# A change to a kernel

A Trainium2 kernel in raw Bass. Each change is traced through the code before it is run; then its result is given, and at the end why.

## The inputs

From the reference program:

~~~python
D_MODEL = 1024
BATCH = 1
SEQ = 256
DEPTH = 1
MIX_WIDTH = D_MODEL
DN_HEADS = 4
DN_HEAD_DIM = MIX_WIDTH // 2 // DN_HEADS
DN_WIDTH = DN_HEADS * DN_HEAD_DIM
CONV_WIDTH = 4
CHUNK = 64
POOL_WINDOWS = (2, 4, 8, 16)
POOL_GROUPS = len(POOL_WINDOWS)
POOL_WIDTH = MIX_WIDTH - DN_WIDTH
POOL_GROUP_DIM = POOL_WIDTH // POOL_GROUPS
IN_WIDTH = 4 * DN_WIDTH + 2 * DN_HEADS + POOL_WIDTH
PEER_HEADS = 8
N_KEYS = 128
N_EXPERTS = N_KEYS * N_KEYS
PEER_QUERY_DIM = 256
PEER_HALF = PEER_QUERY_DIM // 2
PEER_TOPK = 16
PEER_TOKEN_BLOCK = 128
EPS = 1e-6
PLE_DIM = 256
MOBA_HEADS = 8
MOBA_HEAD_DIM = D_MODEL // 16
MOBA_WIDTH = MOBA_HEADS * MOBA_HEAD_DIM
MOBA_BLOCK = 256
MOBA_TOPK = 3
MOBA_Q_CHUNK = 64
RET_HEADS = 4
RET_HEAD_DIM = D_MODEL // 8
RET_WIDTH = RET_HEADS * RET_HEAD_DIM
RET_CHUNK = 256
MIX_WIDTH_2 = MOBA_WIDTH + RET_WIDTH
IN_PROJ_WIDTH = 3 * MOBA_WIDTH + 4 * RET_WIDTH
SEQ_PAD_MULTIPLE = 256
D_FF = 2816
CONV_WIDTH_2 = 3
RMS_EPS = 1e-6
GN_EPS = 1e-5
def setup_inputs(seed=0):
    out = dict(first_inputs(seed))
    for name, value in second_inputs(seed + 1).items():
        if name != "x":
            out[name + "_2"] = value
    return out
def setup_inputs(seed=0):
    import zlib
    import numpy as np
    out = dict(_drawn_inputs(seed))
    spreads = {}
    factors = {'dn_norm_w': 3.133,
     'attn_norm_2': 3.216,
     'ret_norm_2': 7.194,
     'ffn_norm_2': 11.895,
     'conv_b_2': 31.267,
     'ple_norm_2': 200.0,
     'final_norm_2': 23.887,
     'p_2': 8.0,
     'w_ple_2': 8.0,
     'w_ple_gate_2': 8.0}
    for name, (base, spread) in spreads.items():
        noise = np.random.default_rng([zlib.crc32(name.encode()), seed]).standard_normal(out[name].shape)
        drawn = base * np.exp(spread * noise) if base else spread * noise
        out[name] = __import__('jax').numpy.asarray(drawn.astype(out[name].dtype))
    for name, factor in factors.items():
        out[name] = (out[name] * factor).astype(out[name].dtype)
    return out
~~~

## The kernel

This version passes the check below. Parts that the changes do not touch are left out, as marked.

~~~python
import concourse.bass as bass
from concourse import mybir
from contextlib import ExitStack
import numpy as np
F32 = mybir.dt.float32
F32R = mybir.dt.float32r
F16 = mybir.dt.float16
U32 = mybir.dt.uint32
ALU = mybir.AluOpType
ACT = mybir.ActivationFunctionType
AX = mybir.AxisListType
P = 128
# ... lines 13 to 17 left out
DH = 4
NI = TB * DH
# ... lines 20 to 23 left out
EPS = 1e-6
# ... lines 25 to 67 left out
SEMS = """ba_row ba_sb gw_hi gw_lo scale_ok r_norm rt_ps ident_in qk_rn
qk_bc o_rn o_bc k_used tt_ok attn_ready x_in vec_in c1_in gate_w_in row_in wpool_in keys_in c2_in ple_in
out_done dve_step ones_ready w_hi w_lo w_used raw0 raw1 src_hi operand
evac conv_done silu_done qk_sq qk_ss qk_ms qk_sqrt qk_norm ba gate_in gate_sig gate_e gate_l gate_ea
# ... lines 72 to 77 left out
def program(nc, x_tok, vecs, wts, c1, gate_w, rows, w_pool, keys, c2, ple_t, nrows, out):
    ctx = ExitStack()
    with ctx:
# ... lines 81 to 97 left out
        ones = place("ones", [P])
# ... lines 99 to 167 left out
        AmT2 = place("AmT2", [NI, P], at=b)
# ... lines 169 to 174 left out
        I8 = [NI, P]
# ... lines 176 to 199 left out
        col = {}
        c = 0
        for n, w in (("ba", 16), ("beta", 8), ("nbeta", 8), ("t1", 8), ("t2", 8), ("e", 8), ("l", 8), ("ea", 4),
                     ("g", 8), ("gc", 8), ("egc", 4), ("bg", 4), ("kd", 4),
                     ("qk_ms", 16), ("qk_r", 8), ("o_ms", 8), ("o_r", 8)):
            col[n] = tok[:, c:c + w]
# ... lines 206 to 242 left out
        ps = ctx.enter_context(nc.psum_tensor("ps", [P, 8, 512], F32))
        flat = ps[:, :, :].rearrange("p b n -> p (b n)")
        def bank(b0, n, base=0):
            return flat[:, b0 * 512 + base:b0 * 512 + base + n]
        def late(b0, n, base=0):
            return bank((0, 1, 6, 7, 2, 3, 4, 5)[b0], n, base)
# ... lines 249 to 314 left out
        def _(pl):
# ... lines 316 to 336 left out
            def scatter(tb, h, k):
                if k == 0 and h:
                    pl.wait_ge(scat[tb], 16 * TOPK * h)
                pl.indirect_dma_start(
                    out=dense, out_offset=bass.IndirectOffsetOnAxis(ap=spot[:, tb, h, k:k + 1], axis=0),
                    in_=gate[:, tb, h, k:k + 1], in_offset=None, compute_op=ALU.add).then_inc(scat[tb], 16)
# ... lines 343 to 388 left out
        def gemm_tile(pe, j, dst, content=None):
            for n in range(KT):
# ... lines 391 to 393 left out
                m = products(dst, *w_k(j, k), ahi[:, k, :], alo[:, k, :], n == 0, n == KT - 1)
# ... lines 395 to 405 left out
            return buf[:, 2 * q:2 * q + 2, :]
        def along_row(dst, col_):
            return nc.tensor.matmul(dst, col_.to_broadcast([P, P]), ident[:, :], start=True, stop=True)
        def operand_act(act, n, src, q):
            if n:
                act.wait_ge(s["w_used"], USED_BEFORE[n])
            nc.scalar.activation(pair(ahi, q), pair(src, q), ACT.Copy).then_inc(s["src_hi"], 1)
        def operand_dve(dve, n, src, q):
            dve.wait_ge(s["src_hi"], 4 * n + q + 1)
            q = QUARTERS[q] if n == 1 else q
            nc.vector.tensor_tensor(pair(alo, q), pair(src, q), pair(ahi, q).bitcast(F32), ALU.subtract)\
              .then_inc(s["operand"], 1)
        def proj_bank(u):
            return bank((0, 1, 4, 5)[u % 4] if u < 12 else u % 2, T)
        def turned_at(n, k):
            return bank(TURN_BANK[n][k // 2], T, base=k % 2 * T)
        def turned_act(act, n, q, weight):
            act.wait_ge(s["turned"], TURNED[n] + q + 1)
            if n:
                act.wait_ge(s["w_used"], USED_BEFORE[n])
            for k in (2 * q, 2 * q + 1):
                m = nc.scalar.activation(ahi[:, k, :], turned_at(n, k), ACT.Copy, scale=weight(k))
            m.then_inc(s["src_hi"], 1)
        def turned_dve(dve, n, q, weight):
            dve.wait_ge(s["src_hi"], 4 * n + q + 1)
            for k in (2 * q, 2 * q + 1):
                m = nc.vector.scalar_tensor_tensor(alo[:, k, :], turned_at(n, k), weight(k), ahi[:, k, :].bitcast(F32),
                                                   ALU.mult, ALU.subtract)
            m.then_inc(s["operand"], 1)
        mix_weight = lambda k: vcol("norm_mix", k)
        peer_weight = lambda k: vcol("norm_ffn", k)
        mid_weight = lambda k: wm[:, k:k + 1]
        ffn_weight = lambda k: vcol("ffn_norm", k)
        ple_weight = lambda k: vcol("ple_norm", k)
        def of(buf, c):
            return buf[:, c * DH:(c + 1) * DH, :]
        i4 = lambda b0, n=NI: bank(b0, n * P).rearrange("p (i n) -> p i n", n=P)
        @block.tensor
        def _(pe):
            tm = nc.tensor.matmul
            def turn(n, src, q, tbs=range(TB)):
                for k in (2 * q, 2 * q + 1):
                    for tb in tbs:
                        m = nc.tensor.transpose(bank(TURN_BANK[n][q], P, base=k % 2 * T + tb * P),
                                                src[:, tb, k * P:(k + 1) * P], ident[:, :])
                return m
            def token_rows(b4, j, xh, xl, halves=range(4), first=False, last=False):
                for b0 in halves:
                    c = slice(b0 % 2 * 512, (b0 % 2 + 1) * 512)
# ... lines 455 to 477 stand in the diff
                    pe.wait_ge(s["evac"], u - (3 if u < 12 else 1))
                gemm_tile(pe, u % RING, proj_bank(u), 0 if u == 0 else None)
                if u == 1:
                    pe.wait_ge(s["gw_lo"], 1)
                    for k in range(KT):
                        m = products(bank(3, T, base=T)[0:8, :], gw_hi[:, k, :], gw_lo[:, k, :], ahi[:, k, :],
                                     alo[:, k, :], k == 0, k == KT - 1)
                    m.then_inc(s["ba_row"], 1)
                if u == 2:
                    pe.wait_ge(s["ba_sb"], 1)
                    for n in range(TB):
                        m = nc.tensor.transpose(bank(3, 8, base=8 * n), ba[0:8, n * P:(n + 1) * P], ident[0:8, 0:8])
                    m.then_inc(s["ba"], 1)
                if u == 7:
                    pe.wait_ge(s["c1_in"], 16)
                    pe.wait_ge(s["g_ready"], 1)
                    for n in range(TB):
                        tm(bank(3, DH, base=16 + DH * n), U1, col["g"][:, n * DH:(n + 1) * DH], start=True, stop=True)
                    for i in range(NI):
                        m = tm(i4(6)[:, i, :], gbc[:, i, :], U1, start=True, stop=True)
                    m.then_inc(s["gb"], 1)
# ... lines 499 to 504 stand in the diff
                                   sq[:, kind * DH + h, n * P:(n + 1) * P], ones[:, 0:1], start=True, stop=True)
                    m.then_inc(s["qk_ss"], 1)
                if u == 12:
                    pe.wait_ge(s["gexp"], 1)
                    pe.wait_ge(s["qk_rn"], 1)
                    for i in range(NI):
                        m = along_row(bank(6, P, base=i * P), col["qk_r"][:, i:i + 1])
                    m.then_inc(s["qk_bc"], 1)
                if u == 13:
                    pe.wait_ge(s["qk_norm"], 1)
                    for n in range(TB):
                        for h in range(DH):
                            kc = qkv[:, h, n * P:(n + 1) * P]
                            m = tm(i4(4)[:, n * DH + h, :], kc, kc, start=True, stop=True)
                    m.then_inc(s["kk"], 1)
                    for n in range(TB):
                        for h in range(DH):
                            m = nc.tensor.transpose(i4(2)[:, n * DH + h, :], qkv[:, h, n * P:(n + 1) * P], ident[:, :])
                    m.then_inc(s["kvt"], 1)
                if u == 14:
                    pe.wait_ge(s["silu_done"], 2)
                    for n in range(TB):
                        for h in range(DH):
                            m = tm(i4(6)[:, n * DH + h, :], qkv[:, h, n * P:(n + 1) * P],
                                   qkv[:, DH + h, n * P:(n + 1) * P], start=True, stop=True)
                    m.then_inc(s["qkt"], 1)
                if u == 16:
                    pe.wait_ge(s["An_ready"], 1)
                    for i in range(NI):
                        m = nc.tensor.transpose(i4(4)[:, i, :], An[:, i, :], ident[:, :])
                    m.then_inc(s["AnT"], 1)
                if u == 17:
                    pe.wait_ge(s["attn_ready"], 1)
                    pe.wait_ge(s["silu_done"], 3)
                    for n in range(TB):
                        for h in range(DH):
                            m = nc.tensor.transpose(i4(6)[:, n * DH + h, :], qkv[:, 2 * DH + h, n * P:(n + 1) * P],
                                                    ident[:, :])
                    m.then_inc(s["kvt"], 1)
            pe.wait_ge(s["k_used"], 1)
            for l in range(1, 7):
                for c in range(TB):
                    pe.wait_ge(s["amt"], 2 * l - 1 + c)
                    for i in range(c * DH, (c + 1) * DH):
                        m = tm(i4(2)[:, i, :], AmT[l % 2][:, i, :], Tm[:, i, :], start=True, stop=True)
                    m.then_inc(s["U"], 1)
                for c in range(TB):
                    pe.wait_ge(s["U_sb"], 2 * l - 1 + c)
                    pe.wait_ge(s["tt_ok"], 2 * l - 1 + c)
                    if l == 1:
                        pe.wait_ge(s["kv_ready"], 1)
                    if l < 6:
                        for i in range(c * DH, (c + 1) * DH):
                            m = tm(i4(4)[:, i, :], TT[:, i, :], Us[:, i, :], start=True, stop=True)
                    for i in range(c * DH, (c + 1) * DH):
                        m = tm(i4(6)[:, i, :], Us[:, i, :], TT[:, i, :], start=True, stop=True)
                    m.then_inc(s["Tp"], 1)
            pe.wait_ge(s["tt_ok"], 13)
            for i in range(DH):
                m = tm(i4(2)[:, i, :], TT[:, i, :], vb[:, i, :], start=True, stop=True)
            m.then_inc(s["w_ps"], 1)
            pe.wait_ge(s["tt_ok"], 14)
            for h in range(DH):
                m = tm(i4(4)[:, h, :], kbg[:, h, :], TT[:, DH + h, :], start=True, stop=True)
            m.then_inc(s["kcd_ps"], 1)
            for i in range(DH, NI):
                m = tm(i4(2)[:, i, :], TT[:, i, :], vb[:, i, :], start=True, stop=True)
            m.then_inc(s["w_ps"], 1)
            pe.wait_ge(s["w_sb"], 1)
            for h in range(DH):
                m = tm(i4(5)[:, h, :], kdec[:, h, :], Wv[:, h, :], start=True, stop=True)
            m.then_inc(s["s1_ps"], 1)
            def pooling(*groups):
                for g in groups:
                    m = tm(bank(0, T, base=g * T), wp[:, g, :], pa[:, g, PAD:], start=True, stop=True)
                m.then_inc(s["pool_ps"], 1)
            pe.wait_ge(s["wpool_in"], 16)
            pe.wait_ge(s["pooled"], 1)
            pe.wait_ge(s["evac"], N_PROJ1)
            pooling(0, 1)
            pe.wait_ge(s["kcd_sb"], 1)
            pe.wait_ge(s["s1_sb"], 1)
            for h in range(DH):
                m = tm(i4(4)[:, h, :], kcdT[:, h, :], S1[:, h, :], start=True, stop=True)
            m.then_inc(s["vn_ps"], 1)
            for h in range(DH):
                tm(bank(6, P, base=h * T), Wv[:, h, :], attnT[:, h, :], start=True, stop=True)
            pe.wait_ge(s["vn_sb"], 1)
            for h in range(DH):
                o = bank(6, P, base=h * T + P)
                tm(o, S1[:, h, :], qd[:, h, :], start=True, stop=False)
                tm(o, Wv[:, DH + h, :], attnT[:, DH + h, :], start=False, stop=True).then_inc(s["o_ps"], 1)
            pooling(2, 3)
            pe.wait_ge(s["w_sb"], 2)
            for h in range(DH):
                if h % 2 == 0:
                    pe.wait_ge(s["o_sq"], h // 2 + 1)
                for n in range(TB):
                    m = tm(bank(2, 1, base=h * TB + n), sq[:, h, n * P:(n + 1) * P], ones[:, 0:1],
                           start=True, stop=True)
            m.then_inc(s["o_ss"], 1)
            pe.wait_ge(s["w_lo"], W_OUT1 + 1)
            pe.wait_ge(s["operand"], 4 + 1)
            token_rows(4, 0, ahi[:, 4, :], alo[:, 4, :], (1, 2, 3), first=True)
            pe.wait_ge(s["o_rn"], 1)
            pe.wait_ge(s["mix_pool"], 2)
            for i in range(NI):
                m = along_row(bank(0, P, base=i * P), col["o_r"][:, i:i + 1])
                if i % 4 == 3:
                    m.then_inc(s["o_bc"], 1)
            token_rows(4, 0, ahi[:, 4, :], alo[:, 4, :], (0,), first=True).then_inc(s["w_used"], 1)
            for n in range(1, KT - 2):
                k = (n + 4) % KT
                pe.wait_ge(s["w_lo"], W_OUT1 + n + 1)
                pe.wait_ge(s["operand"], 4 + n // 2 + 1)
                token_rows(4, n % RING, ahi[:, k, :], alo[:, k, :]).then_inc(s["w_used"], 1)
            pe.wait_ge(s["w_lo"], W_QUERY)
            pe.wait_ge(s["operand"], 8)
            for b0 in range(4):
                for n in (KT - 2, KT - 1):
                    m = token_rows(4, n % RING, ahi[:, n - 4, :], alo[:, n - 4, :], (b0,))
# ... lines 626 to 635 stand in the diff
            pe.wait_ge(s["yd"], 5)
            for q in range(2, 4):
                turn(2, h32_t, q, (1,)).then_inc(s["turned"], 1)
            pe.wait_ge(s["keys_in"], 16)
            def scores(slot, key):
                for tb in range(TB):
                    m = tm(late(2 + slot % 2, P, base=tb * P), qs[:, slot, tb * P:(tb + 1) * P], key,
                           start=True, stop=True)
                m.then_inc(s["sc_ps"], 1)
            for j in range(4):
                pe.wait_ge(s["w_lo"], W_QUERY + j + 1)
                pe.wait_ge(s["evac"], N_PROJ1 + j - 1)
                gemm_tile(pe, j, late(j % 2, T), 2 if j == 0 else None)
                if j >= 1:
                    pe.wait_ge(s["evac"], N_PROJ1 + j)
                    if j >= 3:
                        pe.wait_ge(s["scores"], j - 2)
                    scores(j - 1, kk[:, j - 1, :])
            with pe.Fori(1, N_QUERY // 4) as i:
                for j in range(4):
                    pe.wait_ge(s["w_lo"], i * 4 + (W_QUERY + j + 1))
                    pe.wait_ge(s["evac"], i * 4 + (N_PROJ1 + j - 1))
                    gemm_tile(pe, j, late(j % 2, T))
                    pe.wait_ge(s["evac"], i * 4 + (N_PROJ1 + j))
                    pe.wait_ge(s["scores"], i * 4 + (j - 2))
                    scores((j - 1) % 4, kk[:, bass.ds(i * 4 + (j - 1), 1), :].rearrange("p a n -> p (a n)"))
            pe.wait_ge(s["evac"], N_PROJ1 + N_QUERY)
            pe.wait_ge(s["scores"], N_QUERY - 2)
            scores(3, kk[:, N_QUERY - 1, :])
            def hidden(j, r):
                gemm_tile(pe, j, late(r, T))
            for n in range(4):
                pe.wait_ge(s["w_lo"], W_EXP + n + 1)
                if n >= 2:
                    pe.wait_ge(s["scores"], N_QUERY - 3 + n)
                hidden(n, n)
            with pe.Fori(1, CHOSEN_AT // 4) as i:
                for n in range(4):
                    pe.wait_ge(s["w_lo"], i * 4 + (W_EXP + n + 1))
                    pe.wait_ge(s["gelu"], i * 4 + (n - 3))
                    hidden(n, n)
            for n in range(CHOSEN_AT, GROUPS_AT):
                pe.wait_ge(s["w_lo"], W_EXP + n + 1)
                pe.wait_ge(s["gelu"], n - (3 if n < CHOSEN_AT + 2 else 1))
                hidden(n % 4, n % 2)
                if n == CHOSEN_AT:
                    pe.wait_ge(s["pick"], NH)
                    pe.wait_ge(s["gelu"], CHOSEN_AT)
                    for q in range(3):
                        picks = (key[:, 0, 1], key[:, 1, 1], gate[:, 1])[q].rearrange("p h k -> p (h k)")
                        m = nc.tensor.transpose(late(2, P, base=q * P), picks, ident[:, :])
                    m.then_inc(s["idxT"], 1)
            def gate_group(j):
                for t in range(GT):
                    for part in range(2):
                        m = tm(late(2 + j, SPLIT, base=t * SPLIT), oh2[:, j, :, t], oh1[:, j, part, :, t],
# ... lines 692 to 757 left out
            def att_scores(h):
# ... lines 759 to 762 left out
                tm(late(2 + h % 2, P), qk2[rows_, jt, 0:P], qk2[rows_, 4 + jt, 0:P], start=True, stop=True)
                tm(late(2 + h % 2, T, base=P), qk2[rows_, jt, P:T], qk2[rows_, 4 + jt, 0:T], start=True, stop=True)\
# ... lines 765 to 773 left out
            def att_out(h):
# ... lines 775 to 780 left out
                tm(o[:, 0:P], vh(0), pT[:, h % 2, 0:P], start=True, stop=True)
                tm(o[:, P:T], vh(0), pT[:, h % 2, P:2 * P], start=True, stop=False)
                tm(o[:, P:T], vh(1), pT[:, h % 2, 2 * P:3 * P], start=False, stop=True).then_inc(s["ao_ps"], 1)
            def ret_scores(r):
# ... lines 785 to 788 left out
                tm(late(2 + r % 2, T), qk2[:, 12 + r, 0:P], qk2[:, 8 + r, 0:T], start=True, stop=True)
                tm(late(2 + r % 2, P, base=T), qk2[:, 12 + r, P:T], qk2[:, 8 + r, P:T], start=True, stop=True)\
# ... lines 791 to 805 left out
            for r in range(RH):
# ... lines 807 to 809 left out
                tm(o(0), rS[:, r, 0:P], vr(0), start=True, stop=True)
                tm(o(1), rS[:, r, P:T], vr(0), start=True, stop=False)
                tm(o(1), rS[:, r, T:T + P], vr(1), start=False, stop=True).then_inc(s["ro_ps"], 1)
            pe.wait_ge(s["ao_sb"], MH)
            pe.wait_ge(s["pt_sb"], MH)
            for b0 in range(4):
                tm(late(4 + b0, 512), ident[:, :], half_row(xt, b0), start=True, stop=False, skip_group_check=True)
# ... lines 817 to 917 left out
        def _(act):
# ... lines 919 to 921 left out
            def row_root(i, tb, c, bias):
                A(root[:, i, tb:tb + 1], ss[:, i, c:c + 1], ACT.Sqrt, scale=1.0 / D, bias=bias).then_inc(s["t_root"], 1)
            act.wait_ge(s["ones_ready"], 1)
            A(warm[:, 0:1], ones[:, 0:1], ACT.Sqrt)
            act.wait_ge(s["x_in"], 16)
            row_squares(0, 0, xt[:, 0, :], sq_t[:, 0, :])
            act.wait_ge(s["t_sq"], 1)
            row_root(0, 0, 0, eps)
            act.wait_ge(s["x_in1"], 16)
            row_squares(0, 2, half_row(xt, 3), half_row(sq_t, 3))
            act.wait_ge(s["t_r"], 1)
            A(half_row(h32_t, 0), half_row(xt, 0), ACT.Copy, scale=r_col[:, 0, 0:1]).then_inc(s["ya"], 1)
            act.wait_ge(s["t_sq"], 2)
            act.wait_ge(s["t_pre"], 1)
            row_root(0, 1, 2, pre[:, 0, 0:1])
            split_hi(act, 0, 0)
            act.wait_ge(s["vec_in"], 16)
            for q in range(4):
                turned_act(act, 0, q, mix_weight)
            for u in range(1, LEAD):
                split_hi(act, u, u % 4)
            def hi_for(u):
                split_hi(act, u + LEAD, (u + LEAD) % 4)
            act.wait_ge(s["gate_w_in"], 16)
            A(gw_hi[:, :, :], gw[:, :, :], ACT.Copy).then_inc(s["gw_hi"], 1)
            for u in range(N_PROJ1):
                hi_for(u)
                act.wait_ge(s["w_used"], u + 1)
                if u < 12:
                    A(qkv[:, u, :], proj_bank(u), ACT.Copy, scale=vcol("conv", 3 * 12 + u))
                    A(qraw[:, u, 3:], proj_bank(u), ACT.Copy).then_inc(s["evac"], 1)
                elif u < 16:
                    A(zs[:, u - 12, :], bank(u % 2, T), ACT.Silu).then_inc(s["evac"], 1)
                else:
                    A(pp[:, u - 16, PAD:], bank(u % 2, T), ACT.Copy).then_inc(s["evac"], 1)
                if u == 3:
                    act.wait_ge(s["gate_in"], 1)
                    A(col["beta"].rearrange("p (n h) -> p n h", n=TB),
                      col["ba"].rearrange("p (n c) -> p n c", n=TB)[:, :, 0:4], ACT.Sigmoid).then_inc(s["gate_sig"], 1)
                    act.wait_ge(s["gate_in"], 2)
                    A(col["e"], col["t2"], ACT.Exp, scale=-1.0).then_inc(s["gate_e"], 1)
                    act.wait_ge(s["row_in"], 16)
                    A(col["ea"], row[:, 4:8], ACT.Exp).then_inc(s["gate_ea"], 1)
                    act.wait_ge(s["gate_e"], 1)
                    A(col["l"], col["e"], ACT.Ln, bias=1.0).then_inc(s["gate_l"], 1)
                if u in (6, 9):
                    kind = (u - 6) // 3
                    half = qkv[:, kind * DH:(kind + 1) * DH, :]
                    act.wait_ge(s["conv_done"], (kind + 1) * DH)
                    A(half, half, ACT.Silu).then_inc(s["silu_done"], 1)
# ... lines 972 to 986 stand in the diff
                if u == 17:
                    act.wait_ge(s["AnT"], 1)
                    A(AnT[:, :, :], i4(4), ACT.Copy).then_inc(s["AnT_sb"], 1)
            for l in range(1, 7):
                for c in range(TB):
                    act.wait_ge(s["U"], 2 * l - 1 + c)
                    A(of(Us, c), of(i4(2), c), ACT.Copy).then_inc(s["U_sb"], 1)
            act.wait_ge(s["w_ps"], 1)
            A(of(Wv, 0), of(i4(2), 0), ACT.Copy).then_inc(s["w_sb"], 1)
            act.wait_ge(s["kcd_ps"], 1)
            A(kcdT[:, :, :], i4(4)[:, 0:DH, :], ACT.Copy).then_inc(s["kcd_sb"], 1)
            act.wait_ge(s["w_ps"], 2)
            A(of(Wv, 1), of(i4(2), 1), ACT.Copy).then_inc(s["w_sb"], 1)
            act.wait_ge(s["s1_ps"], 1)
            A(S1[:, :, :], i4(5)[:, 0:DH, :], ACT.Copy).then_inc(s["s1_sb"], 1)
            def pool_rows(p):
                act.wait_ge(s["pool_ps"], p + 1)
                for g in (2 * p, 2 * p + 1):
                    m = A(h32[:, DH + g, :], bank(0, T, base=g * T), ACT.Copy, scale=vcol("pool_scale", g))
                m.then_inc(s["mix_pool"], 1)
                act.wait_ge(s["mix_pool"], p + 1)
                operand_act(act, 1, h32, QUARTERS[p])
            pool_rows(0)
            A(warm[:, 7:8], ones[:, 0:1], ACT.Sqrt)
            for p in range(2):
                act.wait_ge(s["o_ps"], 2 * p + 2)
                A(sq[:, 2 * p:2 * p + 2, :], bank(6 + p, 2 * T).rearrange("p (h t) -> p h t", h=2), ACT.Square)\
                    .then_inc(s["o_sq"], 1)
            pool_rows(1)
            act.wait_ge(s["o_ms"], 1)
            A(col["o_r"], col["o_ms"], ACT.Sqrt).then_inc(s["o_sqrt"], 1)
            for q in QUARTERS[2:4]:
                act.wait_ge(s["mix_dn"], q + 1)
                operand_act(act, 1, h32, q)
            for n in range(KT):
                if n == KT - 1:
                    act.wait_ge(s["x1"], 2)
                    row_squares(1, 0, xt[:, 0, :], sq_t[:, 0, :])
                    act.wait_ge(s["t_sq"], 3)
                    row_root(1, 0, 0, eps)
                    act.wait_ge(s["x1"], 3)
                    row_squares(1, 1, half_row(xt, 2), half_row(sq_t, 2))
                    act.wait_ge(s["t_r"], 3)
                    A(half_row(h32_t, 0), half_row(xt, 0), ACT.Copy, scale=r_col[:, 1, 0:1]).then_inc(s["ya"], 1)
                    act.wait_ge(s["x1"], 4)
                    row_squares(1, 2, half_row(xt, 3), half_row(sq_t, 3))
                    act.wait_ge(s["t_sq"], 5)
                    act.wait_ge(s["t_pre"], 2)
                    row_root(1, 1, 2, pre[:, 1, 0:1])
                    act.wait_ge(s["t_r"], 4)
# ... lines 1037 to 1124 left out
            A(warm[:, 2:3], ones[:, 0:1], ACT.Sqrt)
# ... lines 1126 to 1129 left out
            A(root[:, 2, :], ss[:, 2, 0:TB], ACT.Sqrt, scale=1.0 / D, bias=eps).then_inc(s["t_root"], 1)
# ... lines 1131 to 1137 left out
            A(root[:, 3, :], ss[:, 3, 0:TB], ACT.Sqrt, scale=1.0 / D, bias=eps).then_inc(s["t_root"], 1)
# ... lines 1139 to 1181 left out
            A(rst[:, 2, :], rst[:, 1, :], ACT.Sqrt).then_inc(s["r_sqrt"], 1)
# ... lines 1183 to 1237 left out
            A(warm[:, 3:4], ones[:, 0:1], ACT.Sqrt)
# ... lines 1239 to 1242 left out
            A(root[:, 6, :], ss[:, 6, 0:TB], ACT.Sqrt, scale=1.0 / D, bias=eps).then_inc(s["t_root"], 1)
            for n in range(1, KT):
                hi_for(W_PLEG + n)
            A(warm[:, 4:5], ones[:, 0:1], ACT.Sigmoid)
# ... lines 1247 to 1257 left out
            A(warm[:, 5:6], ones[:, 0:1], ACT.Sqrt)
# ... lines 1259 to 1270 left out
        def _(dve):
            V = nc.vector
            ch = Chain(dve, s["dve_step"])
            V.memset(eps, EPS)
            V.memset(ones[:, :], 1.0).then_inc(s["ones_ready"], 1)
            V.memset(qraw[:, :, 0:3], 0.0)
            ch(V.memset(pp[:, :, 0:PAD], 0.0))
            def row_inverse(i, tb, t_root):
                dve.wait_ge(s["t_root"], t_root)
                V.reciprocal(r_col[:, i, tb:tb + 1], root[:, i, tb:tb + 1]).then_inc(s["t_r"], 1)
                dve.wait_ge(s["t_r"], t_root)
            def half_sum(i, c, n, at):
                V.tensor_scalar(pre[:, n, at:at + 1], ss[:, i, c:c + 1], 1.0 / D, EPS, ALU.mult, ALU.add)\
# ... lines 1284 to 1290 left out
            row_inverse(0, 1, 2)
            for b0 in (2, 3):
                V.tensor_scalar(half_row(h32_t, b0), half_row(xt, b0), r_col[:, 0, 1:2], None, ALU.mult)\
                 .then_inc(s["yd"], 1)
            split_lo(dve, 0, 0)
            dve.wait_ge(s["vec_in"], 16)
            for q in range(4):
                turned_dve(dve, 0, q, mix_weight)
            for u in range(1, LEAD):
                split_lo(dve, u, u % 4)
            def lo_for(u):
                split_lo(dve, u + LEAD, (u + LEAD) % 4)
            ch(V.tensor_tensor(wm[:, :], vec[:, CV["norm_mid"]:CV["norm_mid"] + KT],
                               vec[:, CV["attn_norm"]:CV["attn_norm"] + KT], ALU.mult))
            bv = lambda n: col[n].rearrange("p (n h) -> p n h", n=TB)
            bav = col["ba"].rearrange("p (n c) -> p n c", n=TB)
            dve.wait_ge(s["gw_hi"], 1)
            V.tensor_tensor(gw_lo[:, :, :], gw[:, :, :], gw_hi[:, :, :].bitcast(F32), ALU.subtract).then_inc(s["gw_lo"], 1)
            for n in range(N_PROJ1):
                if n == 1:
                    dve.wait_ge(s["ba_row"], 1)
                    V.tensor_copy(ba[0:8, :], bank(3, T, base=T)[0:8, :]).then_inc(s["ba_sb"], 1)
                lo_for(n)
                if n < 12:
                    dve.wait_ge(s["evac"], n + 1)
                    for tap in (2, 1):
                        ch(V.scalar_tensor_tensor(qkv[:, n, :], qraw[:, n, tap:tap + T], vcol("conv", tap * 12 + n),
                                                  qkv[:, n, :], ALU.mult, ALU.add))
                    V.scalar_tensor_tensor(qkv[:, n, :], qraw[:, n, 0:T], vcol("conv", n), qkv[:, n, :],
                                           ALU.mult, ALU.add).then_inc(s["conv_done"], 1)
                if n == 2:
                    dve.wait_ge(s["ba"], 1)
                    V.tensor_copy(col["ba"], bank(3, 16)).then_inc(s["gate_in"], 1)
                    dve.wait_ge(s["gate_in"], 1)
                    dve.wait_ge(s["row_in"], 16)
                    ch(V.tensor_tensor(bv("t1"), bav[:, :, 4:8], m3(row[:, 0:4], TB), ALU.add))
                    ch(V.tensor_scalar(col["t2"], col["t1"], -1.0, None, ALU.mult))
                    V.tensor_tensor(col["t2"], col["t1"], col["t2"], ALU.max).then_inc(s["gate_in"], 1)
                if n == 4:
                    dve.wait_ge(s["gate_l"], 1)
                    dve.wait_ge(s["gate_ea"], 1)
                    ch(V.scalar_tensor_tensor(col["l"], col["t1"], 0.0, col["l"], ALU.max, ALU.add))
                    ch(V.scalar_tensor_tensor(bv("g"), bv("l"), -1.0, m3(col["ea"], TB), ALU.mult, ALU.mult))
                    V.tensor_copy(gbc[:, :, :], b3(col["g"], P)).then_inc(s["g_ready"], 1)
                    dve.wait_ge(s["gate_sig"], 1)
                    ch(V.tensor_scalar(col["nbeta"], col["beta"], -1.0, None, ALU.mult))
                if n == 8:
                    dve.wait_ge(s["gb"], 1)
                    ch(V.tensor_copy(col["gc"], bank(3, NI, base=16)))
                    ch(V.tensor_tensor(X[:, :, :], i4(6), b3(col["gc"], P), ALU.subtract))
# ... lines 1341 to 1354 stand in the diff
                                    bank(6, DH * T).rearrange("p (h t) -> p h t", h=DH), ALU.mult)\
                     .then_inc(s["qk_norm"], 1)
                if n == 14:
                    dve.wait_ge(s["gexp"], 1)
                    dve.wait_ge(s["silu_done"], 2)
                    V.tensor_tensor(qd[:, :, :], qkv[:, DH:2 * DH, P:T], eGb[:, :, :], ALU.mult)
                    ch(V.tensor_tensor(col["bg"], col["beta"][:, DH:NI], col["egc"], ALU.mult))
                    dve.wait_ge(s["kk"], 1)
                    for i in range(NI):
                        m = V.scalar_tensor_tensor(An[:, i, :], i4(4)[:, i, :], col["nbeta"][:, i:i + 1], Dm[:, i, :],
                                                   ALU.mult, ALU.mult)
                    m.then_inc(s["An_ready"], 1)
                if n == 15:
                    dve.wait_ge(s["qkt"], 1)
                    V.tensor_tensor(attnT[:, :, :], i4(6), DT[:, :, :], ALU.mult).then_inc(s["attn_ready"], 1)
                    dve.wait_ge(s["An_ready"], 1)
                    ch(V.tensor_tensor(Tm[:, :, :], An[:, :, :], m3(LM0, NI), ALU.mult))
                    V.tensor_tensor(Tm[:, :, :], Tm[:, :, :], m3(ident[:, :], NI), ALU.add)
                if n == 16:
                    dve.wait_ge(s["kvt"], 1)
                    V.tensor_tensor(kdec[:, :, :], i4(2)[:, 0:DH, :], b3(col["kd"], P), ALU.mult)
                    V.tensor_tensor(kbg[:, :, :], i4(2)[:, DH:NI, :], b3(col["bg"], P), ALU.mult).then_inc(s["k_used"], 1)
                if n == 18:
                    dve.wait_ge(s["AnT_sb"], 1)
                    V.tensor_tensor(AmT[1][:, :, :], AnT[:, :, :], m3(LMT[1], NI), ALU.mult).then_inc(s["amt"], 2)
                    ch(V.tensor_tensor(TT[:, :, :], AnT[:, :, :], m3(LMT[0], NI), ALU.mult))
                    V.tensor_tensor(TT[:, :, :], TT[:, :, :], m3(ident[:, :], NI), ALU.add).then_inc(s["tt_ok"], 2)
                    dve.wait_ge(s["kvt"], 2)
                    V.tensor_tensor(vb[:, :, :], i4(6), b3(col["beta"], P), ALU.mult).then_inc(s["kv_ready"], 1)
                    dve.wait_ge(s["conv_done"], 12)
                    ch(V.tensor_tensor(AmT[0][:, :, :], AnT[:, :, :], m3(LMT[2], NI), ALU.mult))
            N = PAD + T
            dve.wait_ge(s["evac"], N_PROJ1)
            for l in range(1, 7):
                for c in range(TB):
                    dve.wait_ge(s["Tp"], 2 * l - 1 + c)
                    if l < 6:
                        V.tensor_tensor(of(Tm, c), of(Tm, c), of(i4(4), c), ALU.add).then_inc(s["amt"], 1)
                    V.tensor_tensor(of(TT, c), of(TT, c), of(i4(6), c), ALU.add).then_inc(s["tt_ok"], 1)
                    if l < 5:
                        ch(V.tensor_tensor(of(AmT[l % 2], c), of(AnT, c), m3(LMT[l + 2], DH), ALU.mult))
                if l == 1:
                    ch(V.tensor_tensor(pa[:, :, 1:N], pp[:, :, 1:N], pp[:, :, 0:N - 1], ALU.add))
                if l == 2:
                    ch(V.tensor_tensor(pb[:, 1:, 3:N], pa[:, 1:, 3:N], pa[:, 1:, 1:N - 2], ALU.add))
                if l == 3:
                    ch(V.tensor_tensor(pa[:, 2:, 7:N], pb[:, 2:, 7:N], pb[:, 2:, 3:N - 4], ALU.add))
                if l == 4:
                    ch(V.tensor_tensor(pb[:, 3, 15:N], pa[:, 3, 15:N], pa[:, 3, 7:N - 8], ALU.add))
                    for g in range(PG):
                        m = V.tensor_tensor(pa[:, g, PAD:], (pa, pb)[g % 2][:, g, PAD:], invc[:, g, :], ALU.mult)
                    ch(m)
                if l == 5:
                    V.tensor_tensor(pa[:, :, PAD:], pa[:, :, PAD:], pp[:, :, PAD:], ALU.subtract).then_inc(s["pooled"], 1)
            dve.wait_ge(s["vn_ps"], 1)
            dve.wait_ge(s["w_sb"], 2)
            V.tensor_tensor(of(Wv, 1), of(Wv, 1), i4(4)[:, 0:DH, :], ALU.subtract).then_inc(s["vn_sb"], 1)
# ... lines 1412 to 1417 stand in the diff
            V.reciprocal(col["o_r"], col["o_r"]).then_inc(s["o_rn"], 1)
            for p in range(2):
                two = lambda b0: bank(b0 + p, 2 * T).rearrange("p (h t) -> p h t", h=2)
                dve.wait_ge(s["o_bc"], p + 1)
                ch(V.tensor_tensor(pair(rn, p), two(0), pair(zs, p), ALU.mult))
                V.scalar_tensor_tensor(pair(h32, p), two(6), vcol("dn_norm"), pair(rn, p), ALU.mult, ALU.mult)\
                 .then_inc(s["mix_dn"], 1)
            for q in range(2):
                dve.wait_ge(s["mix_dn"], q + 1)
                operand_dve(dve, 1, h32, q + 2)
            for n in range(KT):
                if n == KT - 1:
                    x_rows = lambda b0: V.tensor_tensor(half_row(xt, b0), half_row(xt, b0), late(4 + b0, 512), ALU.add)\
                        .then_inc(s["x1"], 1)
                    for b0 in range(3):
                        dve.wait_ge(s["x_ps"], b0 + 1)
                        x_rows(b0)
                    row_inverse(1, 0, 3)
                    V.tensor_scalar(half_row(h32_t, 1), half_row(xt, 1), r_col[:, 1, 0:1], None, ALU.mult)\
                     .then_inc(s["yd"], 1)
                    dve.wait_ge(s["w_used"], W_QUERY)
                    x_rows(3)
                    dve.wait_ge(s["t_sq"], 4)
                    half_sum(1, 1, 1, 0)
                    row_inverse(1, 1, 4)
                    V.tensor_scalar(half_row(h32_t, 3), half_row(xt, 3), r_col[:, 1, 1:2], None, ALU.mult)\
                     .then_inc(s["yd"], 1)
                    for q in range(2):
                        turned_dve(dve, 2, q, peer_weight)
                lo_for(W_OUT1 + n)
            for q in range(2, 4):
                turned_dve(dve, 2, q, peer_weight)
            at = [W_QUERY]
            spent = [0.0]
            def next_tile(n=1):
                for _ in range(n):
                    lo_for(at[0])
                    at[0] += 1
            def spend(us):
                spent[0] += us
                if spent[0] >= BEAT:
                    spent[0] -= BEAT
                    next_tile()
            next_tile(LEAD)
            def top16(vals, idx, data, sets, us):
                def each(one, extra):
                    for k in sets[:-1]:
                        one(k)
                        spend(us + extra)
# ... lines 1467 to 1478 left out
            def candidates(h):
# ... lines 1480 to 1482 left out
                ch(V.tensor_tensor(cand4, over_k(v16[:, :, 0, :]), over_j(v16[:, :, 1, :]), ALU.add))
# ... lines 1484 to 1491 left out
            def locate(h):
# ... lines 1493 to 1500 left out
                for c in range(2):
# ... lines 1502 to 1506 left out
                    ch(V.tensor_reduce(out=key[:, c, :, h, :], in_=eq[:, :, :, :], op=ALU.add, axis=AX.X))
                    spend(0.7)
                where = cf[:, 0, :, :]
                ch(V.scalar_tensor_tensor(where, key[:, 0, :, h, :], float(P), key[:, 1, :, h, :], ALU.mult, ALU.add))
                V.scalar_tensor_tensor(spot[:, :, h, :], where, float(T), b3(count[:, P:], TOPK), ALU.mult, ALU.add)
                spend(0.3)
            def weigh(h):
# ... lines 1514 to 1516 left out
                ch(V.tensor_reduce(out=gsum[:, 1, :], in_=soft, op=ALU.add, axis=AX.X))
                ch(V.reciprocal(gsum[:, 2, :], gsum[:, 1, :]))
# ... lines 1519 to 1615 left out
            for n, b0 in enumerate(BY_HALF):
# ... lines 1617 to 1622 left out
                V.tensor_tensor(half_row(xt, b0), half_row(h32_t, b0), late(4 + b0, 512), ALU.add).then_inc(s["xd"], 1)
# ... lines 1624 to 1626 left out
            V.reciprocal(r_col[:, 2, :], root[:, 2, :]).then_inc(s["t_r"], 1)
# ... lines 1628 to 1638 left out
            V.reciprocal(r_col[:, 3, :], root[:, 3, :]).then_inc(s["t_r"], 1)
# ... lines 1640 to 1645 left out
            def scaled(u, b0, dst):
                dve.wait_ge(s["w_used"], u + 1)
                V.tensor_tensor(dst, late(b0, T), r_row[:, :], ALU.mult).then_inc(s["evac2"], 1)
# ... lines 1649 to 1656 left out
            def att_norm(h):
                dve.wait_ge(s["s_exp"], h + 1)
                ch(V.reciprocal(sums[:, h, 2:4], sums[:, h, 0:2]))
# ... lines 1660 to 1665 left out
            def att_bias(h):
# ... lines 1667 to 1669 left out
                ch(V.scalar_tensor_tensor(sS[:, h % 2, :], dist, slopes[h] * MD ** 0.5, late(2 + h % 2, 3 * P),
                                          ALU.mult, ALU.add))
# ... lines 1672 to 1690 left out
            for p in range(2):
# ... lines 1692 to 1694 left out
                ch(V.tensor_reduce(out=rst[:, 0, 4 * p:4 * p + 4], in_=o, op=ALU.add, axis=AX.X))
# ... lines 1696 to 1700 left out
            V.tensor_scalar(rst[:, 1, :], rst[:, 1, :], 1.0 / P, 1e-5, ALU.mult, ALU.add).then_inc(s["r_ms"], 1)
            lo_for(W_OUT2)
            dve.wait_ge(s["r_sqrt"], 1)
            ch(V.reciprocal(rst[:, 2, :], rst[:, 2, :]))
# ... lines 1705 to 1729 left out
            for f in range(FF):
# ... lines 1731 to 1737 left out
                ch(V.tensor_scalar(fu[:, v, :], up, vcol("conv2", 2 * FF + f), vcol("conv2_b", f), ALU.mult, ALU.add))
                ch(V.scalar_tensor_tensor(fu[:, v, 1:T], up[:, 0:T - 1], vcol("conv2", FF + f), fu[:, v, 1:T],
                                          ALU.mult, ALU.add))
                V.scalar_tensor_tensor(fu[:, v, 2:T], up[:, 0:T - 2], vcol("conv2", f), fu[:, v, 2:T],
                                       ALU.mult, ALU.add).then_inc(s["ff_conv"], 1)
# ... lines 1743 to 1766 left out
            V.reciprocal(r_col[:, 6, :], root[:, 6, :]).then_inc(s["t_r"], 1)
# ... lines 1768 to 1770 left out
            def x_last(g, e, x_):
                ch(V.tensor_tensor(g, g, e, ALU.mult))
                return V.tensor_tensor(x_, x_, g, ALU.add)
# ... lines 1774 to 1834 left out
def kernel(**a):
# ... lines 1836 to 1878 left out
    args = [nc.dram_tensor("in_" + n, v.shape, mybir.dt.from_np(v.dtype), kind="ExternalInput").ap()
            for n, v in arrays.items()]
    args.append(nc.dram_tensor("out_0_dram", (P, TB, D), F32, kind="ExternalOutput").ap())
# ... lines 1882 to 1884 left out
~~~

## The check

Each version is built for the chip and then run in the instruction-level simulator with its race detector on. The run must end, and the outputs must be finite and agree with the reference within bounds. A version can fail by a data race, a semaphore race, a deadlock, NaN or inf, wrong values, a read of memory that it has not written, or a refusal by the build. The simulator fills memory that was never written with NaN and refuses most reads of bytes that still belong to an earlier tile.

## Change 1, to the kernel above

~~~diff
--- before.py
+++ after.py
@@ -455,23 +455,23 @@
                     m = products(late(b4 + b0, 512), xh[:, tokens(b0 // 2)], xl[:, tokens(b0 // 2)],
                                  whi[:, j, c], wlo[:, j, c], first, last)
                 return m
-            def spin(n):
+            def spin(n, dst):
                 for _ in range(n):
-                    tm(bank(2, P), ones[:, :], ones[:, :], start=True, stop=True)
+                    tm(dst, ones[:, :], ones[:, :], start=True, stop=True)
             pe.wait_ge(s["ones_ready"], 1)
-            spin(16)
+            spin(16, bank(2, P))
             pe.wait_ge(s["ident_in"], 16)
             pe.wait_ge(s["ya"], 1)
             pe.wait_ge(s["yd"], 1)
             for q in range(4):
                 turn(0, h32_t, q, (0,))
-            spin(8)
             pe.wait_ge(s["yd"], 2)
             for q in range(2):
                 turn(0, h32_t, q, (1,)).then_inc(s["turned"], 1)
             pe.wait_ge(s["yd"], 3)
             for q in range(2, 4):
                 turn(0, h32_t, q, (1,)).then_inc(s["turned"], 1)
+            spin(4, bank(2, P))
             for u in range(N_PROJ1):
                 pe.wait_ge(s["w_lo"], u + 1)
                 if u >= 4:
@@ -499,6 +499,8 @@
                 if u in (8, 11):
                     kind = (u - 8) // 3
                     pe.wait_ge(s["qk_sq"], kind + 1)
+                    if kind:
+                        pe.wait_ge(s["qk_ms"], 1)
                     for h in range(DH):
                         for n in range(TB):
                             m = tm(bank(2, 1, base=(kind * DH + h) * TB + n),
@@ -626,10 +628,12 @@
                 if b0 < 3:
                     m.then_inc(s["x_ps"], 1)
             m.then_inc(s["w_used"], 2)
+            spin(4, turned_at(2, 7)[:, P:])
             pe.wait_ge(s["ya"], 2)
             pe.wait_ge(s["yd"], 4)
             for q in range(4):
                 turn(2, h32_t, q, (0,))
+            spin(4, turned_at(2, 7)[:, P:])
             pe.wait_ge(s["ya"], 3)
             for q in range(2):
                 turn(2, h32_t, q, (1,)).then_inc(s["turned"], 1)
@@ -972,15 +976,14 @@
                     act.wait_ge(s["silu_done"], kind + 1)
                     A(sq[:, kind * DH:(kind + 1) * DH, :], half, ACT.Square).then_inc(s["qk_sq"], 1)
                 if u == 10:
+                    act.wait_ge(s["qk_ms"], 1)
+                    A(col["qk_r"], col["qk_ms"][:, 0:NI], ACT.Sqrt).then_inc(s["qk_sqrt"], 1)
                     act.wait_ge(s["gsub"], 1)
                     A(Dm[:, :, :], Dm[:, :, :], ACT.Exp)
                     A(DT[:, :, :], DT[:, :, :], ACT.Exp)
                     A(eGb[:, :, :], i4(6)[:, DH:NI, :], ACT.Exp)
                     A(col["egc"], col["gc"][:, DH:NI], ACT.Exp)
                     A(col["kd"], X[:, 0:DH, P - 1:P].rearrange("p h n -> p (h n)"), ACT.Exp).then_inc(s["gexp"], 1)
-                if u == 11:
-                    act.wait_ge(s["qk_ms"], 1)
-                    A(col["qk_r"], col["qk_ms"][:, 0:NI], ACT.Sqrt).then_inc(s["qk_sqrt"], 1)
                 if u == 13:
                     act.wait_ge(s["conv_done"], 12)
                     A(qkv[:, 2 * DH:, :], qkv[:, 2 * DH:, :], ACT.Silu).then_inc(s["silu_done"], 1)
@@ -1341,14 +1344,16 @@
                     V.tensor_tensor(DT[:, :, :], X[:, :, :], m3(CU, NI), ALU.min)
                     V.scalar_tensor_tensor(Dm[:, :, :], X[:, :, :], -1.0, m3(CL, NI), ALU.mult, ALU.min)\
                      .then_inc(s["gsub"], 1)
+                if n == 9:
+                    dve.wait_ge(s["qk_ss"], 1)
+                    V.tensor_scalar(col["qk_ms"][:, 0:NI], bank(2, NI), EPS, None, ALU.add).then_inc(s["qk_ms"], 1)
                 if n == 11:
+                    dve.wait_ge(s["qk_sqrt"], 1)
+                    V.reciprocal(col["qk_r"], col["qk_r"]).then_inc(s["qk_rn"], 1)
+                if n == 12:
                     dve.wait_ge(s["qk_ss"], 2)
-                    V.tensor_scalar(col["qk_ms"][:, 0:NI], bank(2, NI), EPS, None, ALU.add)
                     V.tensor_scalar(col["qk_ms"][:, NI:], bank(2, NI, base=NI), EPS, P * EPS, ALU.add, ALU.mult)\
                      .then_inc(s["qk_ms"], 1)
-                if n == 12:
-                    dve.wait_ge(s["qk_sqrt"], 1)
-                    V.reciprocal(col["qk_r"], col["qk_r"]).then_inc(s["qk_rn"], 1)
                 if n == 13:
                     dve.wait_ge(s["qk_bc"], 1)
                     V.tensor_tensor(qkv[:, 0:DH, :], qkv[:, 0:DH, :],
@@ -1412,6 +1417,7 @@
             for q in range(2):
                 operand_dve(dve, 1, h32, q)
             dve.wait_ge(s["o_ss"], 1)
+            dve.wait_ge(s["qk_ms"], 2)
             V.scalar_tensor_tensor(col["o_ms"], bank(2, NI), 1.0 / P, col["qk_ms"][:, NI:], ALU.mult, ALU.add)\
              .then_inc(s["o_ms"], 1)
             dve.wait_ge(s["o_sqrt"], 1)
~~~

### Trace

1. The diff, hunk by hunk.
- `spin(n, dst)`: the destination becomes an argument. The first spin keeps 16 matmuls in `bank(2, P)`. The spin of 8 between the `tb` 0 and `tb` 1 turns goes away, and a spin of 4 into bank 2 stands after the turns.
- PE, `u == 11`: a new wait `qk_ms >= 1` before the second set of sums in bank 2.
- PE, after the out projection: two spins of 4 into `turned_at(2, 7)[:, P:]`, either side of the `tb` 0 turns.
- ACT: the `qk_r` Sqrt moves from `u == 11` to the head of `u == 10`.
- DVE: `qk_ms` is split into two writes, at `n == 9` (first half) and `n == 12` (second half), each incrementing. The reciprocal moves from `n == 12` to `n == 11`.
- DVE, before `o_ms`: a new wait `qk_ms >= 2`.

2. Does the moved spin overwrite turned data? Turns of set 0 fill `bank(TURN_BANK[0][q], P, base=k % 2 * T + tb * P)`, and `TURN_BANK` is left out. The removed `spin(8)` wrote columns 0..127 of bank 2 after all `tb` 0 turns. Those columns are the `tb` 0 part of an even `k`, had bank 2 been a turn bank, and nothing rewrote them. A version with right values therefore cannot have bank 2 in set 0. The new spin lands in the same columns of a bank that no engine reads until the `u == 8` sums. Those are written by PE itself, which the Trainium skill's PSUM page says lands writes in issue order. The `start=True` clears only bits of bank 2, where no group is open.

3. Operands of the spin. `ones[:, :]` is 128 by 128, written by `V.memset(ones[:, :], 1.0)` and covered by `pe.wait_ge(s["ones_ready"], 1)`. `turned_at(2, 7)` is `bank(TURN_BANK[2][3], T, base=T)`, that is columns 256..511, and `[:, P:]` leaves 384..511: 128 columns in one bank, matching the moving operand. `ones` is placed without `at=`, and `ones[:, 0:1]` is still read near the kernel's end. No printed line lays anything over its other columns.

4. Second spin of set 2, after `turn(2, h32_t, q, (0,))`. Does it destroy a `tb` 0 result? For `k = 7`, `tb` 0 is at 256..383 and `tb` 1 at 384..511. The spin hits only the `tb` 1 part, and `turn(2, h32_t, q, (1,))` for q = 3 writes it later on the same engine. Consumers of set 2 wait on `turned`, whose first increment for this set follows the spin. No reader is loose there.

5. First spin of set 2: it stands before `pe.wait_ge(s["ya"], 2)` and `pe.wait_ge(s["yd"], 4)`, so it touches its bank earlier than any turn did. Who could still be reading that bank? `late` maps 4..7 to banks 2, 3, 4, 5; these hold the x rows, which DVE reads in `x_rows` concurrently. Were `TURN_BANK[2][3]` one of them, this would be a race. The table is left out, so this cannot be settled from print. What can be checked is the other four banks.
- Banks 0 and 1: ACT's `pool_rows` reads are covered by `pe.wait_ge(s["mix_pool"], 2)`; DVE's `two(0)` reads precede `mix_dn`.
- Banks 6 and 7: ACT's Square is covered by `o_sq`; DVE's `two(6)` reads increment `mix_dn`.
- DVE waits `mix_dn` before its last `operand` increments, and PE waits `operand >= 8` before the final rows.
So for 0, 1, 6 and 7 every earlier reader has finished. Bank 5 is excluded for the turns: `x_rows(3)` comes after the `yd` 4 increment, while the `tb` 0 turns wait only for `ya` 2 and `yd` 4. Banks 2, 3 and 4 stay conceivable.

6. The q/k sums, counted. `NI` is `TB * DH`, with T = 256 giving TB = 2, so 8. PE at `u == 8` writes bank 2 columns 0..7, `qk_ss` becomes 1. DVE at `n == 9` waits `qk_ss >= 1` and reads `bank(2, NI)`, the same columns, then `qk_ms` is 1. PE at `u == 11` writes columns 8..15 of the same bank. Could it collide with the DVE read? The skill's PSUM page warns that different columns of one bank still collide, and the new wait `qk_ms >= 1` closes precisely this. `qk_ss` becomes 2, and DVE at `n == 12` reads 8..15; `qk_ms` is 2.

7. Next writer of bank 2: at `u == 13` the transposes into `i4(2)` cover banks 2 and 3. PE first waits `qk_norm >= 1`, which DVE raises at `n == 13`, after the `n == 12` read on its in-order queue. The skill calls VectorE a strict FIFO, and its DRAIN starts each op after the last has emptied. Ordered.

8. Sqrt and reciprocal. ACT at `u == 10` waits `qk_ms >= 1` and reads only `[:, 0:NI]`, which is the part written. `qk_sqrt` then becomes 1, DVE at `n == 11` waits for it, inverts in place and sets `qk_rn`; PE at `u == 12` waits `qk_rn`. DVE's later write of `[:, NI:]` is disjoint from ACT's read.

9. Does a cycle arise? ACT `u == 10` needs DVE `n == 9`. That needs `evac >= 10` (ACT `u == 9`) and `qk_ss` 1 (PE `u == 8`). PE `u == 8` needs `qk_sq` 1 from ACT `u == 6`, which needs `conv_done >= 4` from DVE `n == 3`. All lie behind. PE `u == 11` needs `qk_sq` 2 (ACT `u == 9`) and `qk_ms` 1. DVE `n == 11` needs `evac >= 12`, from ACT `u == 11`, whose `w_used >= 12` belongs to the PE tile issued before the sums; the increment line itself is left out. DVE `n == 12` needs `qk_ss` 2 from PE `u == 11`, and PE `u == 12` waits only on `qk_rn` and `gexp`. `gsub` comes from DVE `n == 8`, ahead of `n == 9`. Every arrow points back.

10. Same-engine read of `qk_ms[:, NI:]` in `o_ms`. The skill warns that DRAIN does not make a read after write safe on VectorE. Formerly the completion reached DVE through `qk_sqrt`; now the second half has no path through `qk_sqrt`, but the `ch` step at `n == 14`, a later DVE instruction that DVE waits for, already covers it, and `dve.wait_ge(s["qk_ms"], 2)` states the order directly. Only DVE increments `qk_ms` in the printed lines, so thresholds 1 and 2 each meet one increment.

11. Weighing. The arithmetic is unchanged, each moved read has its wait, and bank 2 is guarded at both reuses. The riskiest new access is the first spin into `turned_at(2, 7)[:, P:]`; for banks 0, 1, 6 and 7 it is closed by `pe.wait_ge(s["operand"], 8)`. Only an unseen `TURN_BANK[2][3]` among banks 2 to 4 would open a race with `x_rows`. A pass is forecast.

Verdict before the run: it passes the check (chance of passing: 84 in 100).

### Result

The version passed the check. It also gave the right result on a Trainium2 chip.

## Why change 1 passed

A near version failed with a data race:

~~~text
PsumBankConflict: PSUM bank conflict (core 0): DVE READ(ps) and the earlier PE WRITE(ps) both use PSUM bank 2, partitions 0-31, and nothing orders them: the earlier instruction is PE instruction #376 and engine DVE is only synchronized with PE instructions through #320.
Prior Instruction I-1626 :  PE Matmult out=[dt.float32@ps_set+1039:[[4096, 128], [1, 1]]] in=[dt.float32@ones_55_set:[[128, 128], [1, 1]], dt.float32@sq_86_set+1920:[[2048, 128], [1, 128]]] start_tensor_calc=True stop_tensor_calc=True tile_size=(128, 128) tile_position=(0, 0)  update:S[s_qk_ss]++1
[cut]
~~~

From that version to this one:

~~~diff
--- before.py
+++ after.py
@@ -500,4 +500,6 @@
                     kind = (u - 8) // 3
                     pe.wait_ge(s["qk_sq"], kind + 1)
+                    if kind:
+                        pe.wait_ge(s["qk_ms"], 1)
                     for h in range(DH):
                         for n in range(TB):
~~~

The place most easily broken is bank 2 between the two rounds of q/k sums. DVE now reads columns 0..7 at `n == 9`, after `dve.wait_ge(s["qk_ss"], 1)`, while PE at `u == 11` writes columns 8..15 of that bank.

PE's other printed waits there do not cover the read. `evac >= 8` comes from ACT. `qk_sq >= 2` rests on `conv_done >= 8`, which DVE raises at `n == 7`. `w_lo` depends on `LEAD`, left out. In the kernel before the change the read waited for `qk_ss >= 2`, so it followed both rounds.

The near version lacks exactly `if kind:` / `pe.wait_ge(s["qk_ms"], 1)`. Its message names a PE write at `ps` offset 1039, which is bank 2, column 15: kind 1, h 3, n 1, the write that increments `qk_ss`. DVE was synchronized only through PE #320, the write is #376. The message as shown does not print the DVE read's columns; it is the `n == 9` one, since the `n == 12` read waits for `qk_ss >= 2`, which this very write raises.

As what the two accesses share, the message names only the bank and the partitions; the deciding rule, on the skill's PSUM page, is that two engines in one bank and quadrant conflict even at different columns. With the wait, PE starts round two after `qk_ms` is 1, hence after the read. The version gave the right result on a chip; the near version's run on a chip is not shown.

The trace in hindsight. The forecast was right. Step 6 decided it: it named the shared bank, the differing columns and the new wait.

Step 9 says "PE `u == 12` waits only on `qk_rn` and `gexp`". It also waits `w_lo >= 13` and `evac >= 11`, since `u - 1` is 11 there. The latter is raised at the head of ACT `u == 10`, before that iteration waits for `qk_ms` 1 and `gsub`, so no cycle arises.

Step 11 ranked the spin into `turned_at(2, 7)[:, P:]` as riskiest, resting like step 5 on the left-out `TURN_BANK`. The simulator pass answers the doubt over banks 2 to 4 for the checker. Steps 2 and 9 also leaned on left-out lines. Step 7 states the DRAIN rule too strongly, since the skill's page adds that an op that is not held starts earlier; its ordering rests on the in-order queue.

To carry over. When a read of a PSUM bank is moved earlier, between two rounds of matmuls into that bank, check that the second round waits for the read, even where the columns differ.
